# A change to a kernel

A Trainium2 kernel in raw Bass. Each change is traced through the code before it is run; then its result is given, and at the end why.

## The inputs

From the reference program:

~~~python
D_MODEL = 1024
BATCH = 1
SEQ = 128
DEPTH = 2
DEC_BATCH = 1
DEC_SEQ = 512
PAST_LEN = 128
GRID_W = 64
CHUNK = 128
N_MIXERS = 2
N_A = (DEPTH + 1) // 2
N_B = DEPTH // 2
A_HEADS = 4
A_DV = D_MODEL // A_HEADS
A_DK = A_DV // 2
A_IN = 2 * A_HEADS * A_DK + 2 * A_HEADS * A_DV + 4 * A_HEADS
A_FBIAS_LO = 3.0
A_FBIAS_HI = 6.0
B_HEADS = 8
B_DK = D_MODEL // B_HEADS
B_DV = 2 * D_MODEL // B_HEADS
B_IN = 2 * B_HEADS * B_DK + 2 * B_HEADS * B_DV
B_DECAY_BASE = 5.0
ROPE_BASE = 10000.0
D_FF = ((8 * D_MODEL // 3 + 127) // 128) * 128
CONV_W = 3
EPS = 1e-6
kernel_name = 'hybrid_mlstm_retention_diffusion_step'
F32 = jnp.float32
_drawn_inputs = setup_inputs
def setup_inputs(seed: int = 0) -> dict:
    key = jax.random.key(seed)
    ks = jax.random.split(key, 32)
    nrm = lambda k, shape, s: jax.random.normal(k, shape, F32) * s
    f_bias = jnp.linspace(A_FBIAS_LO, A_FBIAS_HI, A_HEADS, dtype=F32)
    b_gate = nrm(ks[10], (N_A, 4, A_HEADS), 0.1)
    b_gate = b_gate.at[:, 1].add(f_bias).at[:, 3].add(f_bias)
    decay = B_DECAY_BASE + jnp.arange(B_HEADS, dtype=F32) + nrm(ks[14], (N_B, 2, B_HEADS), 0.1)
    return {
        'x_prompt': nrm(ks[0], (BATCH, SEQ, D_MODEL), 1.0),
        'x_sample': nrm(ks[1], (DEC_BATCH, DEC_SEQ, D_MODEL), 1.0),
        'state_mlstm_C': nrm(ks[2], (DEC_BATCH, N_A, 2, A_HEADS, A_DK, A_DV), 0.5),
        'state_mlstm_n': nrm(ks[3], (DEC_BATCH, N_A, 2, A_HEADS, A_DK), 0.5),
        'state_mlstm_m': nrm(ks[4], (DEC_BATCH, N_A, 2, A_HEADS), 1.0),
        'state_ret_S': nrm(ks[5], (DEC_BATCH, N_B, 2, B_HEADS, B_DK, B_DV), 1.0),
        'c': nrm(ks[6], (DEC_BATCH, D_MODEL), 1.0),
        'c_ctx': nrm(ks[7], (D_MODEL,), 1.0),
        'norm_gain': 1.0 + nrm(ks[8], (DEPTH, 4, D_MODEL), 0.02),
        'ada_w': nrm(ks[9], (DEPTH, D_MODEL, 6 * D_MODEL), 0.5 * D_MODEL ** -0.5),
        'ada_b': nrm(ks[11], (DEPTH, 6 * D_MODEL), 0.1),
        'ml_w_in': nrm(ks[12], (N_A, D_MODEL, A_IN), D_MODEL ** -0.5),
        'ml_b_gate': b_gate,
        'ml_norm': 1.0 + nrm(ks[13], (N_A, A_HEADS, A_DV), 0.02),
        'ml_w_out': nrm(ks[15], (N_A, A_HEADS * A_DV, D_MODEL), (A_HEADS * A_DV) ** -0.5),
        'ret_w_in': nrm(ks[16], (N_B, D_MODEL, B_IN), D_MODEL ** -0.5),
        'ret_decay': decay,
        'ret_norm': 1.0 + nrm(ks[17], (N_B, B_HEADS, B_DV), 0.02),
        'ret_w_out': nrm(ks[18], (N_B, B_HEADS * B_DV, D_MODEL), (B_HEADS * B_DV) ** -0.5),
        'ffn_w_up': nrm(ks[19], (DEPTH, D_MODEL, 2 * D_FF), D_MODEL ** -0.5),
        'ffn_conv': nrm(ks[20], (DEPTH, CONV_W, 2 * D_FF), 0.5),
        'ffn_conv_b': nrm(ks[21], (DEPTH, 2 * D_FF), 0.02),
        'ffn_w_down': nrm(ks[22], (DEPTH, D_FF, D_MODEL), D_FF ** -0.5),
    }
def setup_inputs(seed=0):
    import zlib
    import numpy as np
    out = dict(_drawn_inputs(seed))
    spreads = {}
    factors = {'ml_norm': 7.803, 'ret_norm': 8.0, 'ffn_conv_b': 4.188}
    for name, (base, spread) in spreads.items():
        noise = np.random.default_rng([zlib.crc32(name.encode()), seed]).standard_normal(out[name].shape)
        drawn = base * np.exp(spread * noise) if base else spread * noise
        out[name] = __import__('jax').numpy.asarray(drawn.astype(out[name].dtype))
    for name, factor in factors.items():
        out[name] = (out[name] * factor).astype(out[name].dtype)
    return out
~~~

## The kernel

This version passes the check below. Parts that the changes do not touch are left out, as marked.

~~~python
from contextlib import ExitStack, contextmanager
import math
import numpy as np
import concourse.bass as bass
from concourse import mybir
F32 = mybir.dt.float32
F32R = mybir.dt.float32r
ACT = mybir.ActivationFunctionType
ALU = mybir.AluOpType
ds = bass.ds
P = 128
D_MODEL = 1024
KT = D_MODEL // P
PROMPT = 128
SAMPLE = 512
TOK = PROMPT + SAMPLE
HALF = TOK // 2
CH = TOK // P
# ... lines 19 to 21 left out
FT = D_FF // P
HALVES = (FT // 2 - 1, FT // 2 + 1)
A_HEADS, B_HEADS = 4, 8
DK, DV = 128, 256
EPS = 1e-6
SLOTS = 4
UNIT = 2048
# ... lines 29 to 40 left out
        self.n, self.turn, self.per = 0, None, 0
    def now(self, back=0):
        n = self.n - back
        return n if self.turn is None else self.turn * self.per + n
    def add(self, k=1):
        self.n += k
        return self.now()
# ... lines 48 to 58 left out
        tally.turn = None
def hybrid_step(nc, x_prompt, x_sample, st_C, st_n, st_m, st_S, c_lat, c_ctx, norm_gain, ada_w, ada_b,
# ... lines 61 to 63 left out
    with ExitStack() as ctx:
        def sb(name, shape, stack=ctx, dt=F32):
            return stack.enter_context(nc.sbuf_tensor(name, shape, dt))
# ... lines 67 to 81 left out
        sq_y = sq[:, 0, :].rearrange("p (n t) -> p n t", n=2)
# ... lines 83 to 90 left out
        ident, mean_w, ones = common[:, 0:P], common[:, P:2 * P], common[:, 2 * P:3 * P]
        h_both = sb("h_both", [P, 2 * KT, TOK], dt=F32R)
        u_high, u_low = h_both[:, 0:KT, :], h_both[:, KT:2 * KT, :]
        w_high = [sb(f"w_high{s}", [P, UNIT], dt=F32R) for s in range(2)]
        ring, ring_low = [], []
# ... lines 96 to 104 left out
            hT = sb("hT", [P, 2 * B_HEADS, TOK], place)
        hT_low = sb("hT_low", [P, 2 * B_HEADS, TOK], mixer, F32R)
        h_units = hT[:, :, :].rearrange("p a t -> p (a t)").rearrange("p (n m) -> p n m", m=UNIT)
# ... lines 108 to 145 left out
        zcol = sb("zcol", [P, 2, B_HEADS], ret_mem)
        cdcol = sb("cdcol", [P, 2, B_HEADS], ret_mem)
        XI = sb("XI", [P, 2, B_HEADS, P], ret_mem)
# ... lines 149 to 154 stand in the diff
        act_low = sb("act_low", [P, max(HALVES), TOK], ffn_mem, F32R)
        w_low = [sb(f"w_low{s}", [P, UNIT], ffn_mem, F32R) for s in range(2)]
        conv = sq
        ffn_mem.close()
        io_mem = ExitStack()
        for s in range(2, SLOTS):
            sb(f"ring_hole{s}", [P, UNIT], io_mem)
        rows = sb("rows", [P, 5, P], io_mem)
        xin = sb("xin", [P, CH, D_MODEL], io_mem)
        io_mem.close()
        krt = hT[:, 0, :]
        early = hT[:, 1:8, :].rearrange("p a t -> p (a t)")[:, 0:2 * UNIT].rearrange("p (s m) -> p s m", s=2)
        PJ = ctx.enter_context(nc.psum_tensor("PJ", [P, 2, 2, 512], F32))
        AT = ctx.enter_context(nc.psum_tensor("AT", [P, 4, 512], F32))
# ... lines 169 to 171 left out
        mean_half = [AT[:, 2 + b, 0:HALF] for b in range(2)]
# ... lines 173 to 175 left out
        ring_full = [sem(f"ring_full{s}") for s in range(SLOTS)]
        made = [sem(f"made{s}") for s in range(SLOTS)]
# ... lines 178 to 181 left out
        early_full, early_made = [sem("early_full0"), sem("early_full1")], [sem("early_made0"), sem("early_made1")]
        gates_in = sem("gates_in")
        h_split, l_split = [sem("h_split0"), sem("h_split1")], [sem("l_split0"), sem("l_split1")]
# ... lines 185 to 189 left out
        sqy_ready, sqy_added = sem("sqy_ready"), sem("sqy_added")
        sqx_ready, sqx_added, sqx_used = sem("sqx_ready"), sem("sqx_added"), sem("sqx_used")
        std_ready, sum_zero, stat_full = sem("std_ready"), sem("sum_zero"), sem("stat_full")
# ... lines 193 to 199 left out
        o_full, o_free, var_ready, hstd_ready = sem("o_full"), sem("o_free"), sem("var_ready"), sem("hstd_ready")
# ... lines 201 to 213 left out
        w_out = [ml_w_out, ret_w_out]
        OUT0_FULL = 2
        OUT0_HALF = KT - OUT0_FULL
        OUT0_HIGH = (None, h_units_high[:, 4, :], h_units_high[:, 3, :], h_units_high[:, 2, :])
        DOWN_HALF = 2 * KT
        EVACS_BEFORE_ML = 3
        EVACS_BEFORE_RET = EVACS_BEFORE_ML + 9 * GROUPS[0] + (OUT0_FULL + 2 * OUT0_HALF + KT + DOWN_HALF) // 2 + FT
        PARTS = [(0, 0), (0, 16), (0, 32), (1, 0), (1, 16), (1, 32)]
# ... lines 222 to 235 stand in the diff
            return KT + 2 * KT * gap + KT * b + k + 1
        FFN = (("up", HALVES[0] // 2, 0), ("down", KT // 2, 0), ("up", HALVES[1] // 2, HALVES[0]),
               ("down", KT // 2, HALVES[0]))
# ... lines 239 to 244 left out
        def _(sp):
            uses = [Tally() for _ in range(SLOTS)]
            def load(slot, src, k, width, outputs):
                if uses[slot].turn is not None or uses[slot].n > 0:
                    sp.wait_ge(made[slot], uses[slot].now())
                dst = ring[slot][:, 0:k * width].rearrange("p (k m) -> p k m", k=k)
                sp.dma_start(dst, src.rearrange("(k p) m -> p k m", p=P)).then_inc(ring_full[slot], 16)
                uses[slot].add(outputs)
            def per(*outputs):
                return {f"s{s}": (uses[s], n) for s, n in enumerate(outputs)}
            splits = [Tally(), Tally()]
# ... lines 256 to 268 left out
            def ada_unit(part, k):
                layer, first = PARTS[part]
                return ada_w[layer, k * P:(k + 1) * P, first * P:first * P + UNIT]
            def load_ada(part, k, slot):
                if uses[slot].n > 0:
                    sp.wait_ge(made[slot], uses[slot].now())
                sp.dma_start(ring[slot][:, :], ada_unit(part, k)).then_inc(ring_full[slot], 16)
                uses[slot].add()
            def load_early(n):
                if n >= 2:
                    sp.wait_ge(early_made[n % 2], n // 2)
                sp.dma_start(early[:, n % 2, :], ada_unit(P_EARLY[n // KT], n % KT)).then_inc(early_full[n % 2], 16)
# ... lines 281 to 286 stand in the diff
            sp.dma_start(rows[:, 2, :], cr[0:P, :]).then_inc(rows_in, 16)
            sp.dma_start(rows[:, 3, :], cr[P:2 * P, :]).then_inc(rows_in, 16)
            sp.dma_start(rows[0:8, 4, :], cr[2 * P:264, :]).then_inc(rows_in, 16)
            sp.dma_start(rows[8:96, 4, :], ffn_conv_b.rearrange("l (t m) -> (l t) m", m=P)).then_inc(rows_in, 16)
            sp.dma_start(xin[:, 0, :], x_prompt[0]).then_inc(x_in[0], 16)
            for c in range(1, CH):
                sp.dma_start(xin[:, c, :], x_sample[0, (c - 1) * P:c * P, :]).then_inc(x_in[c], 16)
            for k in range(KT):
                load_ada(P_START, k, k % SLOTS)
            for layer in range(DEPTH):
# ... lines 297 to 309 left out
                if layer == 0:
# ... lines 311 to 337 left out
                    for k, place in enumerate(GAP_FROM):
                        if place == "hT":
                            load_late(late, P_GAP, k)
                            late += 1
                        else:
                            load_ada(P_GAP, k, 2 if place == "ring2" else 3)
                else:
                    ffn_done = uses[1].now()
                    for s in range(2):
                        sp.wait_ge(l_split[s], splits[s].now())
                        sp.dma_start(ring[s][:, 0:KT * 256].rearrange("p (k m) -> p k m", k=KT),
                                     w[0, :, s * hk:s * hk + 256].rearrange("(k p) m -> p k m", p=P)).then_inc(ring_full[s], 16)
                        uses[s].add(2)
                    sp.wait_ge(made[1], ffn_done)
                    with loop(sp, GROUPS[layer] - 1, **per(4, 4, CH, CH)) as g:
                        load_v(g)
                        load_gates(g)
# ... lines 355 to 365 stand in the diff
                up, down = ffn_w_up[layer], ffn_w_down[layer]
                for kind, turns, first in FFN:
                    start = kind == "up" and first == 0
                    for again in range(2 if kind == "down" and first > 0 else 1):
                        with loop(sp, turns - start, sp0=(splits[0], 1), sp1=(splits[1], 1)) as i:
                            for s in range(2):
                                sp.wait_ge(l_split[s], splits[s].add())
# ... lines 373 to 498 left out
        def _(a):
# ... lines 500 to 530 left out
            def step_of_half(gap, i):
                if i == 0:
                    half_std(0)
                if gap < 3:
                    for k in ADD_AT[gap][i]:
                        square_x(gap, 0, k)
                    if i == STD_AT[gap]:
                        half_std(0)
                    for n in range(SPLIT_AT[gap][i], SPLIT_AT[gap][i + 1]):
                        if n == 0 or (n % 2 == 1 and n < 2 * KT - 1):
                            high_half(gap, 0, (n + 1) // 2)
            def second_half(gap, weights):
                half_std(1)
                if gap < 3:
                    weights()
# ... lines 546 to 566 stand in the diff
                a.activation(w_high[s % 2][:, :], ring[s][:, :], ACT.Copy).then_inc(h_split[s % 2], 1)
            def high_to(s):
                a.wait_ge(ring_full[s], landed[s].add() * 16)
                a.activation(OUT0_HIGH[s], ring[s][:, :], ACT.Copy).then_inc(h_split[s % 2], 1)
            def ada_row_out(part):
                if part in P_EARLY:
                    a.wait_ge(early_made[1], KT // 2 * part)
                elif part == P_OUT:
                    a.wait_ge(early_made[1], KT // 2 * part)
                elif part == P_GAP:
                    for s in (2, 3):
                        outs[s].add()
# ... lines 579 to 588 stand in the diff
            def scaling_start(after):
# ... lines 590 to 595 left out
            def pj(slot):
                a.wait_ge(made[slot], outs[slot].add())
                pjn.add()
                free[(pjn.n - 1) % 2].add()
                return (pjn.n - 1) % 2
# ... lines 601 to 643 left out
            for layer in range(DEPTH):
# ... lines 645 to 790 left out
                if layer == 0:
# ... lines 792 to 795 left out
                    for m in range(OUT0_FULL):
# ... lines 797 to 799 left out
                        a.activation(uT[:, m, :].rearrange("p (b t) -> p b t", b=2), PJ[:, s, :, 0:HALF], ACT.Copy
# ... lines 801 to 803 left out
                    for t in range(2 * OUT0_HALF):
                        b, m = t // OUT0_HALF, OUT0_FULL + t % OUT0_HALF
# ... lines 806 to 836 stand in the diff
                        a.activation(conv[:, b, :].rearrange("p (b t) -> p b t", b=2), PJ[:, s, :, 0:HALF],
                                     ACT.Identity, scale=cols[:, ds(t + (COL_CONV + (layer * 3 + 1) * 2 * FT + b * FT), 1)],
                                     bias=cols[:, ds(t + (COL_CONVB + layer * 2 * FT + b * FT), 1)]).then_inc(conv_begun, 1)
                        if b == 0:
                            a.wait_ge(pj_free[s], free[s].now())
# ... lines 842 to 854 left out
                for kind, turns, first in FFN:
# ... lines 856 to 862 left out
                    elif first == 0:
                        with loop(a, turns, **tallies) as i:
                            for j in range(2):
                                down_tile(j)
                                high_weights(j)
                    else:
                        gap = 2 * layer + 1
# ... lines 870 to 881 stand in the diff
            for n, (c, half) in enumerate(OUT_ORDER):
# ... lines 883 to 885 left out
                a.activation(xin[:, c, half * 4 * P:(half + 1) * 4 * P], out_bank[n], ACT.Copy).then_inc(out_by_scalar, 1)
        @block.vector
        def _(v):
            own, pjn, stn = Tally(), Tally(), Tally()
            free, cvn, gen, hd = [Tally(), Tally()], Tally(), Tally(), Tally()
            turnn = Tally()
            outs = [Tally() for _ in range(SLOTS)]
# ... lines 893 to 895 left out
            def pj(slot):
                v.wait_ge(made[slot], outs[slot].add())
                pjn.add()
                return (pjn.n - 1) % 2
# ... lines 900 to 946 left out
            def step_of_half(gap, i):
                if i == 0:
                    half_rstd(0)
                add_y(gap, 0, ADD_AT[gap][i])
                if gap < 3:
                    if i == STD_AT[gap]:
                        half_rstd(0)
                    split_half(gap, 0, SPLIT_AT[gap][i], SPLIT_AT[gap][i + 1])
            def second_half(gap, between):
                half_rstd(1)
                add_y(gap, 1, range(KT))
                if gap < 3:
                    between()
                    half_rstd(1)
                    split_half(gap, 1, 0, 2 * KT)
            def low_h(k):
                v.wait_ge(hth_ready, [0, 2 * A_HEADS][layer] + k + 1)
                low = h_both[:, KT + k, :] if layer == 0 else hT_low[:, k, :]
                v.tensor_tensor(low, hT[:, k, :], h_both[:, k, :].bitcast(F32), ALU.subtract).then_inc(htl_ready, 1)
            def low_to(s):
                v.wait_ge(h_split[s % 2], highs[s % 2].add())
# ... lines 968 to 977 stand in the diff
                                ).then_inc(l_split[s % 2], 1)
# ... lines 979 to 1016 left out
            for layer in range(DEPTH):
# ... lines 1018 to 1259 left out
                if layer == 0:
                    low_to(1)
                    for k in range(2, 2 * A_HEADS):
                        low_h(k)
                    low_to(2)
                    low_to(3)
                    v.wait_ge(x_back, 16)
                    for i in range(OUT0_HALF + 1):
                        if i == 4:
                            low_weights(0)
                        step_of_half(0, i)
                    def parameters():
                        modulate(P_OUT)
                        pre_factor(1, 0)
                        low_weights(1)
                    second_half(0, parameters)
                    modulate(P_GAP)
# ... lines 1277 to 1279 left out
                    for s in range(1, SLOTS):
                        outs[s].add(4)
                    for s in (2, 3):
                        outs[s].add()
                else:
                    for k in range(10, 2 * B_HEADS):
# ... lines 1286 to 1295 stand in the diff
                        if u == 2 * KT - 2:
                            low_weights(0)
                        if u >= KT - 1:
                            step_of_half(2, u - KT + 1)
# ... lines 1300 to 1306 stand in the diff
                    v.wait_ge(conv_begun, cvn.add())
                    pieces = ((0, 0, 1, PROMPT), (0, PROMPT, (HALF - PROMPT) // GRID_W, GRID_W),
# ... lines 1309 to 1339 left out
                for kind, turns, first in FFN:
# ... lines 1341 to 1347 left out
                    else:
# ... lines 1349 to 1354 left out
                        else:
                            gap = 2 * layer + 1
                            for t in range(DOWN_HALF):
                                j, m, b = t % 2, t % KT, t // KT
                                s = pj(j)
# ... lines 1360 to 1370 stand in the diff
            for n in range(OUT_BY_VECTOR, len(OUT_ORDER)):
                c, half = OUT_ORDER[n]
# ... lines 1373 to 1375 left out
        def _(pe):
            full = [Tally() for _ in range(SLOTS)]
            pjn, free = Tally(), [Tally(), Tally()]
            hrn, splits = Tally(), [Tally(), Tally()]
# ... lines 1380 to 1385 left out
            def pj_slot():
                s = pjn.n % 2
                pjn.add()
                pe.wait_ge(pj_free[s], free[s].now())
                free[s].add()
                return s
# ... lines 1392 to 1395 left out
                pe.matmul(rstd[:, 512:TOK], ones, d[:, 512:TOK], start=True, stop=True).then_inc(rstd_full, 1)
# ... lines 1397 to 1406 stand in the diff
            def x_stat_second(gap, k):
                pe.wait_ge(sqx_ready, 2 * KT * gap + KT + k + 1)
                pe.matmul(mean_half[1], mean_w, sq_x[:, k % 2, :], start=(k == 0), stop=(k == KT - 1)
                          ).then_inc(sqx_used if k < KT - 1 else stat_full, 1)
            pe.wait_ge(const_in, 16)
            pe.wait_ge(rows_in, 160)
            s = pj_slot()
# ... lines 1414 to 1416 left out
            def silu(k):
                return silu_c[:, 0:32] if k == 0 else silu_c[:, 30 + 2 * k:32 + 2 * k]
            def ada_out(j, k):
                return ada_sums[32 * j:32 * j + (32 if k == 0 else 2), :]
            def ada_step(part, k, slot):
                if k == 0 and part > 0:
                    pe.wait_ge(ada_row, part)
                unit(slot)
                for j in range(4):
                    ins = pe.matmul(ada_out(j, k), silu(k), ring[slot][:, j * 512:(j + 1) * 512],
                                    start=(k == 0), stop=(k == KT - 1))
                ins.then_inc(made[slot], 1)
            def early_step(n, part, k):
# ... lines 1430 to 1436 stand in the diff
                ins.then_inc(early_made[n % 2], 1)
            def ada_turn(part):
                pe.wait_ge(ada_row, part + 1)
                if part > 0:
                    pe.wait_ge(mod_ready, part)
                for t in range(4):
                    ins = pe.transpose(AT[:, 0, t * P:(t + 1) * P], ada_rows[:, t * P:(t + 1) * P], ident)
                ins.then_inc(ada_done, 1)
            def project_split(weights_high, weights_low, kts, at, step, high, low, s, source_ready=None):
                for k in range(kts):
                    if source_ready:
                        split, before = source_ready
# ... lines 1449 to 1455 left out
            def half_tile(weights_high, weights_low, kts, at, step, high, low, s, b, before=None):
                for k in range(kts):
                    if before:
                        before(k)
                    for n, (w, x) in enumerate(((weights_high, high), (weights_high, low), (weights_low, high))):
                        ins = pe.matmul(PJ[:, s, b, 0:HALF], w[:, at + k * step:at + k * step + P],
# ... lines 1462 to 1468 stand in the diff
                        pe.wait_ge(ul_ready, u_count(gap, b, k))
                        for m in range(2):
                            at = ats[m] + k * step
                            for n, (w, x) in enumerate(((weights_high, u_high), (weights_high, u_low), (weights_low, u_high))):
                                ins = pe.matmul(PJ[:, slots[m], b, 0:HALF], w[:, at:at + P], x[:, k, b * HALF:(b + 1) * HALF],
# ... lines 1474 to 1485 stand in the diff
                for k in range(KT):
                    ins = pe.transpose(PJ[:, s, k // 4, (k % 4) * P:(k % 4 + 1) * P], xin[:, c, k * P:(k + 1) * P], ident)
                ins.then_inc(turned, 1)
            pe.wait_ge(silu_ready, 2)
            for k in range(KT):
                ada_step(P_START, k, k % SLOTS)
                if k == 1:
                    first_rstd()
            ada_turn(P_START)
            for layer in range(DEPTH):
# ... lines 1496 to 1510 left out
                def split_unit(slot):
                    full[slot].add()
                    pe.wait_ge(l_split[slot % 2], splits[slot % 2].add())
# ... lines 1514 to 1583 left out
                def between(n):
                    early_step(n, P_EARLY[n // KT], n % KT)
                    if n == 9:
                        ada_turn(P_EARLY[0])
                if layer == 0:
# ... lines 1589 to 1593 left out
                    for g in range(GROUPS[0]):
# ... lines 1595 to 1602 left out
                        for hh in range(2):
# ... lines 1604 to 1635 left out
                            for c in range(CH):
# ... lines 1637 to 1644 left out
                                ins.then_inc(o_full, 1)
                            if hh == 0:
                                gate(2)
                            elif not last:
                                q_tile(1)
                            else:
                                out_ahead((1, (1, 2, 3, 4, 5)))
# ... lines 1652 to 1658 stand in the diff
                    def ret_group(last):
                        kv()
                        pe.wait_ge(rope_ready, ron.add())
                        for hh in range(2):
                            pe.wait_ge(h_ready, hrn.now())
# ... lines 1664 to 1704 left out
                if layer == 0:
                    pe.wait_ge(h_ready, A_HEADS)
                    out_ahead((0, range(KT - 2, KT)), (1, range(KT - 2, KT)))
                    late = 2 * KT
                    def gap_step(k):
                        nonlocal late
                        if GAP_FROM[k] == "hT":
                            early_step(late, P_GAP, k)
                            late += 1
                        else:
                            ada_step(P_GAP, k, 2 if GAP_FROM[k] == "ring2" else 3)
                    for t in range(2 * OUT0_HALF):
                        b, m = t // OUT0_HALF, OUT0_FULL + t % OUT0_HALF
                        j = m // 2
                        if b == 0 and m % 2 == 0:
                            split_unit(j)
                        def before(k):
                            if t == 0:
                                pe.wait_ge(htl_ready, k + 1)
                            if t == OUT0_HALF and k == 5:
# ... lines 1725 to 1730 stand in the diff
                            early_step(late, P_OUT, t - 2)
                            late += 1
                        elif t == 2 + KT:
                            ada_turn(P_OUT)
                            gap_step(0)
# ... lines 1736 to 1762 stand in the diff
                        pe.wait_ge(l_split[j], splits[j].add())
                        for b in range(out_per):
                            s = pj_slot()
                            if kind == "up":
                                ins = project_split(w_high[j], w_low[j], KT, b * KT * P, P, u_high, u_low, s)
# ... lines 1768 to 1770 left out
                    if kind == "down" and first > 0:
                        gap = 2 * layer + 1
                        for t in range(DOWN_HALF):
                            j, b = t % 2, t // KT
                            pe.wait_ge(l_split[j], splits[j].add())
                            def before(k):
                                if t == 0:
# ... lines 1778 to 1785 stand in the diff
                    begun = 0
# ... lines 1787 to 1804 left out
            pe.wait_ge(x_added, 2 * KT * 3 + KT)
# ... lines 1806 to 1812 stand in the diff
                for k in range(4 * n - 8, 4 * n - 4):
# ... lines 1814 to 1848 left out
        for part, sign in enumerate((-1.0, 1.0)):
# ... lines 1850 to 1853 left out
def kernel(**inputs):
# ... lines 1855 to 1859 left out
    for name, a in {**given, **{"k_" + n: a for n, a in shape_constants().items()}}.items():
        arrays[f"in_{name}"] = a
        args.append(nc.dram_tensor(f"in_{name}", a.shape, mybir.dt.from_np(a.dtype), kind="ExternalInput").ap())
    for i, shape in enumerate(_OUTS):
        args.append(nc.dram_tensor(f"out_{i}", shape, F32, kind="ExternalOutput").ap())
    args.append(nc.dram_tensor("x_saved_dram", (P, KT, TOK), F32, kind="Internal").ap())
# ... lines 1866 to 1868 left out
~~~

## The check

Each version is built for the chip and then run in the instruction-level simulator with its race detector on. The run must end, and the outputs must be finite and agree with the reference within bounds. A version can fail by a data race, a semaphore race, a deadlock, NaN or inf, wrong values, a read of memory that it has not written, or a refusal by the build. The simulator fills memory that was never written with NaN and refuses most reads of bytes that still belong to an earlier tile.

## Change 1, to the kernel above

~~~diff
--- before.py
+++ after.py
@@ -149,6 +149,14 @@
         Sst = sb("Sst", [P, 2, 4, DV], ret_mem)
         swapped = Sst[:, :, :, :].rearrange("p d s v -> p (d s v)").rearrange("p (q t) -> p q t", t=SAMPLE)
         ret_mem.close()
+        turn_mem = ExitStack()
+        sb("turn_hole", [P, 4 * B_HEADS], turn_mem)
+        turn, turn_low = [], []
+        for s in range(2):
+            with ExitStack() as place:
+                turn.append(sb(f"turn{s}", [P, UNIT], place))
+            turn_low.append(sb(f"turn_low{s}", [P, UNIT], turn_mem, F32R))
+        turn_mem.close()
         mixer.close()
         ffn_mem = ExitStack()
         act_high = sb("act_high", [P, max(HALVES), TOK], ffn_mem, F32R)
@@ -222,14 +230,18 @@
         P_START, P_EARLY, P_OUT, P_GAP, P_TURN = 0, (1, 2), 3, 4, 5
         GAP_FROM = ("hT", "hT", "ring2", "hT", "hT", "ring3", "hT", "hT")
         GAP_EARLY = 2
+        OUT1_SLOT = (2, 3, 0, 1, 2, 3, 0, 1, 2, 3, 0, 1, 2, 3)
+        TURN_N = 2 * KT + KT + GAP_FROM.count("hT")
+        OUT1_N = TURN_N + KT - len(OUT1_SLOT)
         GROUP = ((0, PROMPT), (PROMPT, TOK))
         HALF_GROUPS = (((0, 0, PROMPT), (1, PROMPT, HALF)), ((1, HALF, TOK),))
         ADD_AT = (((), (0, 1), (2, 3, 4), (5, 6, 7), (), (), ()),
-                  ((0, 1), (2, 3, 4), (5, 6, 7), (), (), (), (), (), ()),
-                  ((0, 1), (2, 3, 4, 5, 6, 7), (), (), (), (), (), (), ()),
-                  ((0, 1), (2, 3, 4), (5, 6, 7), (), (), (), (), (), ()))
-        STD_AT = (4, 3, 2)
-        SPLIT_AT = ((0, 0, 0, 0, 0, 0, 4, 16), (0, 0, 0, 0, 3, 7, 11, 14, 16, 16), (0, 0, 0, 3, 7, 11, 15, 16, 16, 16))
+                  ((0,), (1, 2), (3, 4), (5, 6, 7), (), (), (), (), ()),
+                  ((0, 1, 2), (3, 4, 5), (6, 7), (), (), (), (), (), ()),
+                  ((0,), (1, 2), (3, 4), (5, 6, 7), (), (), (), (), ()))
+        STD_AT = (4, 4, 3)
+        SPLIT_AT = ((0, 0, 0, 0, 0, 0, 4, 16), (0, 0, 0, 0, 0, 0, 3, 7, 10, 16), (0, 0, 0, 0, 3, 7, 11, 16, 16, 16))
+        DOWN_WIDE = HALVES[1] * P
         def sums_of(gap, b):
             return 15 * gap + ((10 if gap == 0 else 8) if b == 0 else 15)
         def u_count(gap, b, k):
@@ -281,6 +293,20 @@
             def load_late(n, part, k):
                 sp.wait_ge(early_made[n % 2], n // 2)
                 sp.dma_start(h_units[:, n % 2, :], ada_unit(part, k)).then_inc(early_full[n % 2], 16)
+            def load_turn(k):
+                n = TURN_N + k
+                sp.wait_ge(early_made[n % 2], n // 2)
+                sp.dma_start(turn[n % 2][:, :], ada_unit(P_TURN, k)).then_inc(early_full[n % 2], 16)
+            def load_out1(u):
+                m = u % KT
+                if u < len(OUT1_SLOT):
+                    load(OUT1_SLOT[u], w_out[1][0, :, m * P:(m + 1) * P], 2 * KT, P, 1)
+                else:
+                    n = OUT1_N + u
+                    sp.wait_ge(early_made[n % 2], n // 2)
+                    sp.dma_start(turn[n % 2][:, :].rearrange("p (k m) -> p k m", m=P),
+                                 w_out[1][0, :, m * P:(m + 1) * P].rearrange("(k p) m -> p k m", p=P)
+                                 ).then_inc(early_full[n % 2], 16)
             sp.wait_ge(rows_zero, 1)
             sp.dma_start(rows[0:96, 1, :], ada_b.rearrange("l (t m) -> (l t) m", m=P)).then_inc(rows_in, 16)
             cr = ffn_conv.rearrange("l w (t m) -> (l w t) m", m=P)
@@ -355,11 +381,15 @@
                         load_qk(g + 1)
                     load_v(GROUPS[layer] - 1)
                     load_gates(GROUPS[layer] - 1)
-                    for u in range(2 * KT):
-                        m = u % KT
-                        load(2 + u % 2, w_out[1][0, :, m * P:(m + 1) * P], 2 * KT, P, 1)
-                        if 1 <= u <= KT:
-                            load_ada(P_TURN, u - 1, (u - 1) % 2)
+                    for u in range(4):
+                        load_out1(u)
+                    sp.wait_ge(o_full, CH * A_HEADS + B_HEADS)
+                    load_turn(0)
+                    load_turn(1)
+                    for u in range(4, 2 * KT):
+                        load_out1(u)
+                        if 5 <= u < 3 + KT:
+                            load_turn(u - 3)
                     for s in range(2):
                         splits[s].add(3 * GROUPS[1] + KT)
                         start_up(s)
@@ -546,21 +576,29 @@
                     for k in range(KT):
                         square_x(gap, 1, k)
                     half_std(1)
+                    if gap == 0:
+                        ada_row_out(P_GAP)
                     for k in range(KT):
                         high_half(gap, 1, k)
             def high_h(k, heads):
                 a.wait_ge(h_ready, heads)
                 a.activation(h_both[:, k, :], hT[:, k, :], ACT.Copy).then_inc(hth_ready, 1)
-            def y_half(gap, n, m, b, slot):
-                s = pj(slot)
+            def y_half(gap, n, m, b, s):
                 square_y(gap, n, PJ[:, s, b, 0:HALF])
                 a.activation(uT[:, m, b * HALF:(b + 1) * HALF], PJ[:, s, b, 0:HALF], ACT.Copy).then_inc(pj_free[s], 1)
-            def high_weights(s, before=None):
+            def high_weights(s, wide=UNIT):
                 a.wait_ge(ring_full[s], landed[s].add(2) * 16)
                 a.wait_ge(made[s], outs[s].now())
-                if before is not None:
-                    a.wait_ge(made[before], outs[before].now())
-                a.activation(w_high[s][:, :], ring[s][:, :], ACT.Copy).then_inc(h_split[s], 1)
+                a.activation(w_high[s][:, 0:wide], ring[s][:, 0:wide], ACT.Copy).then_inc(h_split[s], 1)
+            def high_out1(u):
+                if u < len(OUT1_SLOT):
+                    slot = OUT1_SLOT[u]
+                    src = ring[slot]
+                    a.wait_ge(ring_full[slot], landed[slot].add() * 16)
+                else:
+                    src = turn[u % 2]
+                    a.wait_ge(early_full[u % 2], 16 * ((OUT1_N + u) // 2 + 1))
+                a.activation(w_high[u % 2][:, :], src[:, :], ACT.Copy).then_inc(h_split[u % 2], 1)
             def high_unit(s, before):
                 a.wait_ge(ring_full[s], landed[s].add() * 16)
                 a.wait_ge(made[before], outs[before].now())
@@ -579,10 +617,12 @@
                         landed[s].add()
                     a.wait_ge(early_made[1], KT // 2 * P_OUT + (KT - GAP_EARLY) // 2)
                     a.wait_ge(made[3], outs[3].now())
+                elif part == P_TURN:
+                    a.wait_ge(early_made[1], (TURN_N + KT) // 2)
                 else:
-                    for s in range(SLOTS) if part == P_START else range(2):
-                        outs[s].add(KT // (SLOTS if part == P_START else 2))
-                    a.wait_ge(made[3 if part == P_START else 1], outs[3 if part == P_START else 1].now())
+                    for s in range(SLOTS):
+                        outs[s].add(KT // SLOTS)
+                    a.wait_ge(made[3], outs[3].now())
                 if part > 0:
                     a.wait_ge(ada_done, part)
                 a.activation(ada_rows, ada_sums, ACT.Copy).then_inc(ada_row, 1)
@@ -806,31 +846,37 @@
                         i = t - OUT0_HALF
                         if i >= 0:
                             step_of_half(0, i)
-                        y_half(0, 2 * OUT0_FULL + t, m, b, m // 2)
+                        y_half(0, 2 * OUT0_FULL + t, m, b, pj(m // 2))
                         if i == 2:
                             high_weights(0)
                         if i == 3:
                             ada_row_out(P_OUT)
                     step_of_half(0, OUT0_HALF)
                     second_half(0, lambda: high_weights(1))
-                    ada_row_out(P_GAP)
                 else:
                     for k in range(2 * B_HEADS - 2, 2 * B_HEADS):
                         high_h(k, A_HEADS + B_HEADS)
                     for u in range(2 * KT):
-                        i = u - KT
-                        y_half(2, u, u % KT, u // KT, 2 + u % 2)
+                        if u < len(OUT1_SLOT):
+                            a.wait_ge(made[OUT1_SLOT[u]], outs[OUT1_SLOT[u]].add())
+                        else:
+                            a.wait_ge(early_made[u % 2], (OUT1_N + u) // 2 + 1)
+                        pjn.add()
+                        s = (pjn.n - 1) % 2
+                        free[s].add()
+                        if u == KT - 1:
+                            y_half(2, u, u % KT, u // KT, s)
                         if u + 2 < 2 * KT:
-                            high_unit(2 + u % 2, 2 + u % 2)
+                            high_out1(u + 2)
+                        elif u + 2 == 2 * KT:
+                            high_weights(0)
+                        if u != KT - 1:
+                            y_half(2, u, u % KT, u // KT, s)
                         if u == KT:
                             ada_row_out(P_TURN)
-                            for s in range(2):
-                                landed[s].add(KT // 2)
-                        if u == 2 * KT - 2:
-                            high_weights(0, 2)
-                        if i >= -1:
-                            step_of_half(2, i + 1)
-                    second_half(2, lambda: high_weights(1, 3))
+                        if u >= KT - 1:
+                            step_of_half(2, u - KT + 1)
+                    second_half(2, lambda: high_weights(1))
                 def up_pair(t, tile, s_in):
                     for b in range(2):
                         s = pj(s_in)
@@ -870,12 +916,15 @@
                         for t in range(DOWN_HALF):
                             j, m, b = t % 2, t % KT, t // KT
                             s = down_tile(j)
+                            if t != KT - 1:
+                                if t + 2 < DOWN_HALF:
+                                    high_weights(j, DOWN_WIDE)
+                                elif t + 2 == DOWN_HALF and layer == 0:
+                                    high_unit(0, 0)
                             a.wait_ge(pj_free[s], free[s].now())
                             square_y(gap, t, uT[:, m, b * HALF:(b + 1) * HALF])
-                            if t + 2 < DOWN_HALF:
-                                high_weights(j)
-                            elif t + 2 == DOWN_HALF and layer == 0:
-                                high_unit(0, 0)
+                            if t == KT - 1:
+                                high_weights(j, DOWN_WIDE)
                             if t >= KT - 1:
                                 step_of_half(gap, t - KT + 1)
                         second_half(gap, lambda: high_unit(1, 1))
@@ -968,10 +1017,16 @@
                 v.tensor_tensor(ring_low[s][:, :], ring[s][:, :], OUT0_HIGH[s].bitcast(F32), ALU.subtract
                                 ).then_inc(l_split[s % 2], 1)
             highs = [Tally(), Tally()]
-            def low_weights(s):
+            def low_weights(s, wide=UNIT):
                 v.wait_ge(h_split[s], highs[s].add())
-                v.tensor_tensor(w_low[s][:, :], ring[s][:, :], w_high[s][:, :].bitcast(F32), ALU.subtract
+                v.tensor_tensor(w_low[s][:, 0:wide], ring[s][:, 0:wide], w_high[s][:, 0:wide].bitcast(F32), ALU.subtract
                                 ).then_inc(l_split[s], 1)
+            def low_out1(u):
+                src, low = ((ring[OUT1_SLOT[u]], ring_low[OUT1_SLOT[u]]) if u < len(OUT1_SLOT) else
+                            (turn[u % 2], turn_low[u % 2]))
+                v.wait_ge(h_split[u % 2], highs[u % 2].add())
+                v.tensor_tensor(low[:, :], src[:, :], w_high[u % 2][:, :].bitcast(F32), ALU.subtract
+                                ).then_inc(l_split[u % 2], 1)
             def low_unit(s):
                 v.wait_ge(h_split[s % 2], highs[s % 2].add())
                 v.tensor_tensor(ring_low[s][:, :], ring[s][:, :], w_high[s % 2][:, :].bitcast(F32), ALU.subtract
@@ -1286,10 +1341,10 @@
                         low_h(k)
                     for u in range(2 * KT):
                         if u + 2 < 2 * KT:
-                            low_unit(2 + u % 2)
+                            low_out1(u + 2)
                         if u == KT - 1:
                             v.wait_ge(x_back, 32)
-                        if u == KT + 1:
+                        if u == KT + 2:
                             modulate(P_TURN)
                             pre_factor(1, 1)
                             post_factor(1, 1)
@@ -1300,7 +1355,7 @@
                     second_half(2, lambda: low_weights(1))
                     pjn.add(2 * KT)
                     for s in range(SLOTS):
-                        outs[s].add(KT // 2 if s < 2 else KT)
+                        outs[s].add(OUT1_SLOT.count(s))
                 def taps(t, b):
                     s = pjn.n % 2
                     pjn.add()
@@ -1360,11 +1415,11 @@
                                 y = uT[:, m, b * HALF:(b + 1) * HALF]
                                 v.tensor_tensor(y, PJ[:, s, b, 0:HALF], y, ALU.add).then_inc(pj_free[s], 1)
                                 if t + 2 < DOWN_HALF:
-                                    low_weights(j)
-                                elif t + 2 == DOWN_HALF and layer == 0:
-                                    low_unit(0)
+                                    low_weights(j, DOWN_WIDE)
                                 if t >= KT - 1:
                                     step_of_half(gap, t - KT + 1)
+                                if t + 2 == DOWN_HALF and layer == 0:
+                                    low_unit(0)
                             second_half(gap, lambda: low_unit(1))
                         for s in range(2):
                             free[s].n = pjn.n // 2
@@ -1397,10 +1452,11 @@
             def y_stat(gap, b):
                 pe.wait_ge(sqy_added, sums_of(gap, b))
                 ins = pe.matmul(mean_half[b], mean_w, sum_half[:, b, :], start=True, stop=(b == 0))
-                if b == 1:
-                    pe.wait_ge(sqy_ready, 2 * KT * (gap + 1))
-                    ins = pe.matmul(mean_half[b], mean_w, sq_y[:, 1, :], start=False, stop=True)
-                ins.then_inc(stat_full, 1)
+                if b == 0:
+                    ins.then_inc(stat_full, 1)
+            def y_stat_last(gap):
+                pe.wait_ge(sqy_ready, 2 * KT * (gap + 1))
+                pe.matmul(mean_half[1], mean_w, sq_y[:, 1, :], start=False, stop=True).then_inc(stat_full, 1)
             def x_stat_first(gap):
                 pe.wait_ge(sqx_added, KT * (gap + 1))
                 pe.matmul(mean_half[0], mean_w, sum_half[:, 0, :], start=True, stop=True).then_inc(stat_full, 1)
@@ -1430,7 +1486,7 @@
                 if k == 0:
                     pe.wait_ge(ada_row, part)
                 pe.wait_ge(early_full[n % 2], 16 * (n // 2 + 1))
-                rows_at = early[:, n % 2, :] if n < 2 * KT else h_units[:, n % 2, :]
+                rows_at = early[:, n % 2, :] if n < 2 * KT else h_units[:, n % 2, :] if n < TURN_N else turn[n % 2]
                 for j in range(4):
                     ins = pe.matmul(ada_out(j, k), silu(k), rows_at[:, j * 512:(j + 1) * 512],
                                     start=(k == 0), stop=(k == KT - 1))
@@ -1462,7 +1518,7 @@
                                         x[:, k, b * HALF:(b + 1) * HALF],
                                         start=(k == 0 and n == 0), stop=(k == kts - 1 and n == 2))
                 return ins
-            def lead_pair(gap, weights_high, weights_low, ats, step, slot, beside):
+            def lead_pair(gap, weights_high, weights_low, ats, step, slot, beside, between=None):
                 slots = [pj_slot(), pj_slot()]
                 for b in range(2):
                     for k in range(KT):
@@ -1474,12 +1530,15 @@
                                                 start=(k == 0 and n == 0), stop=(k == KT - 1 and n == 2))
                             if b == 1 and k == KT - 1:
                                 ins.then_inc(made[slot], 1)
-                        if b == 0 and k == 1:
-                            y_stat(gap, 1)
+                        if b == 0 and k == 0:
+                            y_stat_last(gap)
                     if b == 0:
                         for k in range(KT):
                             x_stat_second(gap, k)
-                            beside(k)
+                            if beside:
+                                beside(k)
+                        if between:
+                            between()
             for c in range(CH):
                 pe.wait_ge(x_in[c], 16)
                 s = pj_slot()
@@ -1652,7 +1711,7 @@
                             turn_back()
                 else:
                     split_unit(0)
-                    lead_pair(1, w_high[0], ring_low[0], (0, P), 256, 0, lambda k: None)
+                    lead_pair(1, w_high[0], ring_low[0], (0, P), 256, 0, None)
                     hrn.n = scn.n = A_HEADS
                     stc.n, qzn.n = 2 * A_HEADS, 2 * A_HEADS
                     pe.wait_ge(ml_zero, 6)
@@ -1725,6 +1784,8 @@
                                 y_stat(0, 0)
                             if t == OUT0_HALF + 4 and k == 4:
                                 x_stat_first(0)
+                            if t == 2 * OUT0_HALF - 1 and k == KT - 1:
+                                y_stat(0, 1)
                         half_tile(OUT0_HIGH[j], ring_low[j], KT, (m % 2) * P, 2 * P, h_both[:, 0:KT, :], h_both[:, KT:, :],
                                   pj_slot(), b, before).then_inc(made[j], 1)
                         if 2 <= t < 2 + KT:
@@ -1736,27 +1797,34 @@
                         elif t == 3 + KT:
                             gap_step(1)
                     pe.wait_ge(l_split[0], splits[0].add())
-                    lead_pair(0, w_high[0], w_low[0], (0, KT * P), P, 0, lambda k: gap_step(k) if k >= GAP_EARLY else None)
-                    ada_turn(P_GAP)
+                    lead_pair(0, w_high[0], w_low[0], (0, KT * P), P, 0,
+                              lambda k: gap_step(k) if k >= GAP_EARLY else None, lambda: ada_turn(P_GAP))
                 else:
                     out_ahead_split((0, range(10, 2 * KT)), (1, range(10, 2 * KT)))
-                    ada_step(P_TURN, 0, 0)
+                    early_step(TURN_N, P_TURN, 0)
                     for u in range(2, 2 * KT):
                         j, b = u % 2, u // KT
-                        split_unit(2 + j)
+                        if u < len(OUT1_SLOT):
+                            split_unit(OUT1_SLOT[u])
+                            low, tile_made = ring_low[OUT1_SLOT[u]], made[OUT1_SLOT[u]]
+                        else:
+                            pe.wait_ge(l_split[j], splits[j].add())
+                            low, tile_made = turn_low[j], early_made[j]
                         def before(k):
                             if u == KT and k == 6:
                                 y_stat(2, 0)
-                            if u == KT + 1 and k == KT:
+                            if u == KT + 2 and k == 2:
                                 ada_turn(P_TURN)
-                            if u == KT + 2 and k == 4:
+                            if u == KT + 3 and k == 6:
                                 x_stat_first(2)
-                        half_tile(w_high[j], ring_low[2 + j], 2 * KT, 0, P, h_both, hT_low, pj_slot(), b, before
-                                  ).then_inc(made[2 + j], 1)
+                            if u == 2 * KT - 1 and k == KT + 3:
+                                y_stat(2, 1)
+                        half_tile(w_high[j], low, 2 * KT, 0, P, h_both, hT_low, pj_slot(), b, before
+                                  ).then_inc(tile_made, 1)
                         if u <= KT:
-                            ada_step(P_TURN, u - 1, (u - 1) % 2)
+                            early_step(TURN_N + u - 1, P_TURN, u - 1)
                     pe.wait_ge(l_split[0], splits[0].add())
-                    lead_pair(2, w_high[0], w_low[0], (0, KT * P), P, 0, lambda k: None)
+                    lead_pair(2, w_high[0], w_low[0], (0, KT * P), P, 0, None)
                 for kind, turns, first in FFN:
                     out_per = 2 if kind == "up" else 1
                     def ffn_unit(j, source_ready=None):
@@ -1778,8 +1846,10 @@
                                     pe.wait_ge(act_ready, FT * layer + first + k + 1)
                                 if t == KT and k == 6:
                                     y_stat(gap, 0)
-                                if gap < 3 and t == KT + 3 and k == 7:
+                                if gap < 3 and t == KT + 4 and k == 8:
                                     x_stat_first(gap)
+                                if t == DOWN_HALF - 1 and k == 9:
+                                    y_stat(gap, 1)
                             half_tile(w_high[j], w_low[j], HALVES[1], 0, P, act_high, act_low, pj_slot(), b, before
                                       ).then_inc(made[j], 1)
                         continue
@@ -1806,7 +1876,7 @@
             for n in range(2):
                 for k in range(4 * n, 4 * n + 4):
                     out_turn(n, k)
-            y_stat(3, 1)
+            y_stat_last(3)
             for s in range(2):
                 pe.wait_ge(pj_free[s], free[s].now())
             for n in range(2, 4):
~~~

### Trace

1. The hunks in the diff's order.
 - Memory: `turn_mem` adds a hole of 32 columns, then `turn[s]` and `turn_low[s]`, nested in `mixer` after `ret_mem` closes.
 - Constants: `OUT1_SLOT`, `TURN_N`, `OUT1_N`, `DOWN_WIDE`; new `ADD_AT`, `STD_AT`, `SPLIT_AT`.
 - sp: `load_turn`, `load_out1`, and a wait on `o_full` before the turn loads.
 - Scalar: `ada_row_out(P_GAP)` moves into `second_half`; `y_half` takes a PJ slot; `high_weights` takes a width; `high_out1` is new; the layer-1 loop and the down loop are reordered.
 - Vector: `low_weights` takes a width; `low_out1` is new; the `modulate` place and the `outs` totals change.
 - PE: `y_stat` is split with `y_stat_last`; `early_step` reads `turn`; `lead_pair` gains `between`; stat places move.

2. Indices. `GAP_FROM.count("hT")` is 6, so `TURN_N` = 16+8+6 = 30 and `OUT1_N` = 30+8-14 = 24. Turn units are n = 30..37. The out1 units u = 14, 15 are n = 38, 39. Parity: 38 % 2 = 0 = 14 % 2, and 39 is odd, so `turn[u % 2]` is the buffer that `load_out1` fills as `turn[n % 2]`.

3. Early counts. Unit n waits for `early_made[n%2]` at n//2: for n = 30 and 31 that is 15, all earlier units of the parity. For n = 32 it is 16, after turn step 0. For n = 38 it is 19, after n = 36. PE waits on `early_full` at 16*(n//2+1), 256 for n = 30. Scalar waits at 16*((24+14)//2+1) = 320, the 20th load of parity 0. These agree.
 Does `ada_row_out(P_TURN)` wait enough? `(30+8)//2` = 19 on `early_made[1]`: odd n = 1..37 are 19 units, the last being turn step 7. PE runs in order, so all eight steps are in. Other early waits are unaltered.

4. Issue order on sp. u = 0..3 go to slots 2, 3, 0, 1. Then `o_full` is awaited, then turn 0 and 1, then u = 4.. with `load_turn(u-3)` for u = 5..10, that is k = 2..7. u = 14 and 15 follow.
 Could sp block a need? u = 4 (slot 2) waits for `made[2]` from u = 0, which `out_ahead_split` makes before turn step 0. u = 5 needs u = 1. Turn 2 needs turn step 0, after `out_ahead_split`. PE at u needs unit u and then turn u-1; u = 6 needs made of u = 2; turn 3 needs turn step 1, done in PE's u = 2. At u = 10, turn 7 needs step 5, done after PE's u = 6. u = 14 waits for step 6, after PE's u = 7. No cycle.

5. Slots 0 and 1. Retention group loads used slots 0 and 1 as well (`per(4, 4, CH, CH)`). u = 2 and 3 load them after `made[0]` and `made[1]` reach the group totals. Does `ring_low[0]` still hold low halves used by PE? Those were read by the gate products that made the slots; `low_out1(2)` writes after the load landed, hence after them. For a scalar or vector reader of `ring[0]`, the split readers precede PE's use through `l_split`. The slot totals: 14 units give counts 0:3, 1:3, 2:4, 3:4. Vector adds `OUT1_SLOT.count(s)`; scalar adds per u; sp adds per load; PE's increments are one per u < 14. `out_ahead_split` makes u = 0 and 1 on slots 2 and 3, in lines left out, consistent with `OUT1_SLOT[0:2]`.

6. `full`, `landed`. `split_unit(slot)` adds to `full` for slots as used. Scalar's `landed` for u = 0 and 1 is advanced in unseen lines; `high_out1(u+2)` advances the rest. The removed `landed[s].add(KT//2)` for s < 2 matched ada loads now gone. In FFN `high_weights` uses `landed[s].add(2)*16`; its argument of 2 belongs to sp's split halves and is unchanged.

7. Split parity. `split_unit` uses `l_split[slot % 2]`; `OUT1_SLOT[u] % 2` equals u % 2 for all u. `high_out1` and `low_out1` increment index u % 2. sp's `splits[s].add(3*GROUPS[1]+KT)`: eight units per parity across 16 u, the same as before.

8. `w_high` overwrite. `high_out1(u+2)` writes `w_high[u%2]`, which PE's unit u reads. In scalar's trip u the wait for `made` of u precedes it. Vector's `low_out1(u)` read of `w_high` precedes PE's unit u by `l_split`. At u = 14, `high_weights(0)` waits for `made[0]` at `outs[0].now()`; unit 14's end was awaited through `early_made[0]` at 20 at the top of the trip. For `high_weights(1)` in `second_half`, trip 15 awaited `early_made[1]` at 20. The removed `before` waits are covered.
 Does `low_out1(u+2)` overwrite `ring_low` still read? Slot reuse is four apart and the load awaited `made`. `turn_low` is written for the first time at u = 14, 15.

9. Does `w_low[0]` in `ffn_mem`, written by `low_weights(0)` at u = 14, overlap `turn`, `hT_low` or `turn_low`? The addresses need omitted sizes. The earlier version wrote `w_low[0]` at u = 14 while PE still read `hT_low` for u = 15, so `act_low` or a like buffer lies between. `turn_low[1]` is new and read by PE for u = 15 while `w_low[0]` is written. `ffn_mem` is `act_high` and `act_low`, each `max(HALVES)` × 640. `D_FF` is 2816, `FT` = 22, halves 10 and 12, so 12×640×4 = 30720 B each. `w_low[0]` starts 61440 B after the mixer base. `hT_low` is 16×640×4 = 40960 B, maybe preceded by `hT`. If `hT` is inside `mixer` the base moves.

10. Placement of `turn_low`. `turn_hole` is 128 B at the `ret_mem` start. `turn[s]` is entered on `place`, freed at once, then `turn_low[s]` takes the same address.
 So `turn[0]` and `turn_low[0]` share bytes: `turn_low[s]` lies over `turn[s]`. `low_out1` writes low over src elementwise in place with identical steps. `ring` and `ring_low` appear to be built the same way, for `hT` is likewise entered on `place`, and `low_unit` runs `tensor_tensor(ring_low, ring, w_high)`. After the in-place write, does anything read `turn` raw? Scalar's read precedes by `h_split`. Reloading `turn[0]` after unit 14 does not occur. An F32R handle and an F32 handle at one address are ordered by semaphores.

11. The extents: `turn_low[0]` spans 128 to 8320 B past the ret base, `turn_low[1]` 8320 to 16512 B. If `mixer` begins with `hT_low` and the ret base is 40960 B or more past it, `turn_low[1]` ends near 57472 B plus any other mixer buffers; `w_low[0]` at 61440 B lies beyond. Intermediate mixer lines are left out. The 128-byte hole spans 4*B_HEADS columns, exactly the leading `zcol`/`cdcol`-like state, suggesting deliberate placement.

12. Are ret buffers under `turn` dead at turn 0? sp waits `o_full` at CH*4+8 = 28. `o_full` increments per head: A contributes one per head-chunk or one per head; `ins.then_inc(o_full, 1)` stands after a chunk loop, while its indentation places it per c, giving CH*A_HEADS = 20 for layer 0. B gives 8, one per head. So 28 is the last output matmul of the last head. Readers of `XI` or decay masks that feed it are done before that matmul. Whether a state update or the post-gate reads ret buffers later is in omitted lines; the hole keeps the first 32 columns.

13. Stat split. `y_stat(gap,1)` now runs at t = 15 of the last tile, needing `sqy_added` = `sums_of(gap,1)` = 15*gap+15. Which y squares feed it? Sum up to the 15th of 16 squares; the last is added by `y_stat_last` at start=False. The additions need squares through t = 14, available once tile 14 is evacuated. Scalar at t = 14 squares before tile 15's end. Do the adds come in time without waiting on tile 15? The 15th add takes the 15th square. `mean_half[1]` is AT bank 3; `mean_half[0]` is bank 2. `ada_turn(P_GAP)` uses bank 0, so the open group is not cleared, and `ada_sums` lies in an omitted bank used beside stats already.
 For gap 1 and 3, y_stat at t = 15, k = 9; gap 3 `y_stat_last(3)` is after the out turns, group opened in the down loop. Bank 3 in between: do `out_turn` transposes for gap 3 use AT bank 3? They write `out_bank[n]`, defined out of sight. At n = 0, 1 these ran before `y_stat(3,1)` formerly, so a bank 3 clash would now clear bits. PJ has four banks and AT others; the `pj_free` wait after `y_stat_last` suggests n = 2, 3 use PJ, so n = 0, 1 use AT banks 0 and 1.

14. Gap 0: `lead_pair` runs `between` = `ada_turn(P_GAP)` after b = 0; it waits for `ada_row` 5, which scalar issues in `second_half` after `half_std(1)`. That needs x stats, completed by `x_stat_second`. `high_half` follows; vector's `modulate(P_GAP)` stays after `second_half`. PE's b = 1 products need `ul_ready`, produced after scalar's row copy, which needs no later PE work beyond gap steps and `ada_done`. No cycle.

15. STD and ADD. Gap 1: adds finish at i = 3, STD at 4; split 3 at i = 6. Scalar and vector share tables. PE's `x_stat_first` moves to t = KT+4, k = 8; squares at i = 3 are trip t = 10, awaiting tile 10, so PE at t = 12 has them coming. Gap 2: adds end at i = 2, u = 9; stat at u = 11. `ada_turn(P_TURN)` at u = 10 needs `ada_row` from scalar trip 8. Vector's modulate at u = 10 needs `ada_done`; before that it issued `low_out1(12)`, so PE reaches unit 10. Closed. At u = 10, does vector do split work needing the new modulation earlier? Gap 2 splits start at i = 4, u = 11.

16. Narrow weights: `DOWN_WIDE` = 1536; `half_tile` with kts = 12, step 128 reads 0..1535. The final `high_unit(0,0)` is full width. Reordered `low_unit(0)` after `step_of_half` at t = 14: scalar's `high_unit` awaits only `made`, no cycle. Scalar's high at t before `square_y` reads `uT`, independent.

17. The riskiest access is `turn` over retention memory and near `w_low`; the `o_full` wait and the 61440 B offset bear on it, with some placement unseen. Every count tested agrees, so the forecast is a pass.

Verdict before the run: it passes the check (chance of passing: 72 in 100).

### Result

The version failed with a data race.

~~~text
RaceCondition: Single-core race (core 0)
WRITE(w_low0) without proper synchronization with prior op READ(turn_low1) which is PE instruction #8798, but this WRITE is only synchronized with PE instructions through #8795.
Prior Instruction I-11555 :  PE Matmult out=[dt.float32@PJ_set+1536:[[2048, 128], [1, 320]]] in=[dt.float32r@h_both_set+320:[[10240, 128], [1, 320]], dt.float32r@turn_low1_set:[[2048, 128], [1, 128]]] start_tensor_calc=False stop_tensor_calc=False tile_size=(128, 128) tile_position=(0, 0) 
Current Instruction I-4816 : DVE TensorTensor wait:S[h_split0]>=51 out=[dt.float32r@w_low0_set:[[2048, 128], [1, 2048]]] in=[dt.float32@ring0_set:[[2048, 128], [1, 2048]], dt.float32@w_high0_set:[[2048, 128], [1, 2048]]] op=AluOpType.subtract  update:S[l_split0]++1
~~~

## Trying a fix

PE #8798 reads `turn_low1` while Vector writes `w_low0`. Output offset 1536 is `PJ[:, 1, 1]`, input offset 320 is `k = 0`, `b = 1`: the third product of unit 15, with #8795 likely the end of unit 14. Scalar's trip 14 awaits unit 14, issues `high_weights(0)`, and Vector's `low_weights(0)` at `u == 2 * KT - 2` inherits only that. `w_low0` starts 61440 B into `ffn_mem`. With ring slots 2 and 3 and `hT` likely ahead of the retention memory, `turn_low1` spans about 65664 to 73856 B and overlaps it. The line placing `turn_low` set this off. A repair can order the write after unit 15; a Vector wait needs no unseen address and leaves Scalar's copy early. `low_weights(1)` already follows unit 15 through Scalar.

~~~diff
--- before.py
+++ after.py
@@ -1350,4 +1350,5 @@
                             post_factor(1, 1)
                         if u == 2 * KT - 2:
+                            v.wait_ge(early_made[1], (OUT1_N + 2 * KT - 1) // 2 + 1)
                             low_weights(0)
                         if u >= KT - 1:
~~~

The new wait is 39 // 2 + 1 = 20 on `early_made[1]`, the increment of unit 15's last product, so every read of `turn_low1` precedes the write. Unit 15 needs `low_out1(15)`, issued at Vector's u = 13, and Scalar's trips 13 and 14; Vector's steps 7 and 8 of gap 2 hold no work. A cycle could arise only if Vector fed `sqy_added` in left-out lines. Faults in gaps 2 and 3 may still be hidden. Chance of passing: 80 in 100.

The patched version passed the check.

The pass confirms that Vector's wait removes the race without a deadlock; the patched version was not run on a chip. It cures the fault: the last product of unit 15 raises the count. It gives up `low_weights(0)` overlapping unit 15. Scalar's trip 15, which awaits unit 15, could supply the order instead if `high_weights(0)` moved behind that wait (not run). The byte offsets remain a guess at left-out lines, but the race message itself shows that `turn_low1` and `w_low0` share bytes. "A cycle could arise only if" is too narrow: another engine feeding `sqy_added` could wait on Vector.

## Why change 1 failed

The deciding rule is that two engines' accesses to the same SBUF bytes, at least one of them a write, need an order through semaphores, direct or by way of other engines; the Trainium skill ("Trainium Architecture — The Big Picture") calls unsynced concurrent access to the same memory a real hazard. Before the change, unit 15 read `ring_low[3]`, which that version's pass puts away from `w_low[0]`, so covering unit 14 was enough. A chip is exposed too: unit 15 has 48 matmuls, 16 of which read `turn_low[1]`, and the bytes can change while they run (not run).

The trace in hindsight. Step 9 reached the right pair and left it open, and step 11 closed it wrongly. Step 11 says "if `mixer` begins with `hT_low`" and puts the end of `turn_low[1]` near 57472 B, short of `w_low[0]`. That premise was never tested, and step 17 then leaned on the offset.

The printed `io_mem` opens with `ring_hole2` and `ring_hole3`, two `UNIT` buffers that keep `xin` off slots 2 and 3 while `P_START` loads them. So 16384 B of ring likely lead the mixer, and with the 40960 B of `hT_low` the retention base is likely 57344 B or a little more. Any base between 44928 and 61312 B gives an overlap.

Step 9 had noted that PE reads `turn_low[1]` during the write, so only disjoint bytes could have made it safe. Step 8's coverage of unit 14 is right but does not extend to unit 15.

Step 15 reads `SPLIT_AT` one step late. Step i runs the splits from `SPLIT_AT[gap][i]` to `SPLIT_AT[gap][i + 1]`, so gap 1's first three run at i = 5, and gap 2's at i = 3, u = 10, not at i = 4, u = 11. That error did no harm, because `modulate(P_TURN)` stands before `step_of_half` in Vector's trip 10. Two smaller slips did not decide the result: step 13's t = 15 is t = 11 in gap 0, where it is still the 16th square, and in step 16 `high_unit` awaits `ring_full` as well as `made`.

To carry over. When a change places new buffers in a memory region that a later phase reuses, derive the base from every sibling allocation, including holes, and check each engine's last access to a new buffer against the later phase's writes that land on its bytes. Between two engines' SBUF accesses, disjoint bytes need no order; shared bytes need one if either access is a write, and it may run through another engine.
